# A change to a kernel

A Trainium2 kernel in raw Bass. Each change is traced through the code before it is run; then its result is given, and at the end why.

## The inputs

From the reference program:

~~~python
D_MODEL = 1024
BATCH = 1
SEQ = 512
DEPTH = 1
HEAD_DIM = 64
ATTN_HEADS = 8
ATTN_W = ATTN_HEADS * HEAD_DIM
CONV_W = 256
MEM_HEADS = 4
MEM_W = MEM_HEADS * HEAD_DIM
MIX_W = ATTN_W + CONV_W + MEM_W
N_MEM = 256
DILATED_PATTERNS = ((128, 1), (512, 4), (2048, 16))
ROPE_THETA = 500000.0
ROT_DIM = HEAD_DIM // 4
CONV_K = 31
FFN_CONV_K = 3
D_FF = 2816
IN_COLS = 3 * ATTN_W + 2 * CONV_W + MEM_W
SPLITS = (ATTN_W, 2 * ATTN_W, 3 * ATTN_W, 3 * ATTN_W + 2 * CONV_W)
NORM_EPS = 1e-6
NEG_INF = -1e30
DEPTH_2 = 2
FOX_HEADS = 8
NSA_HEADS = 8
NSA_KV_HEADS = 2
NSA_GROUP = NSA_HEADS // NSA_KV_HEADS
CMP_BLOCK = 32
CMP_STRIDE = 16
CMP_HIDDEN = 4 * HEAD_DIM
SEL_BLOCK = 64
SEL_TOPK = 16
WINDOW = 512
Q_BLOCK = 128
ROPE_DIM = HEAD_DIM // 4
D_FF_2 = 4 * D_MODEL
RMS_EPS = 1e-6
FORGET_BIAS_INIT = 3.0
FORCE_SCORE = 1e6
NEG_BIG = -1e30
FOX_W = FOX_HEADS * HEAD_DIM
NSA_W = NSA_HEADS * HEAD_DIM
KV_W = NSA_KV_HEADS * HEAD_DIM
D_IN = sum(SPLITS_2)
def setup_inputs(seed=0):
    out = dict(first_inputs(seed))
    for name, value in second_inputs(seed + 1).items():
        if name != "x":
            out[name + "_2"] = value
    return out
def setup_inputs(seed=0):
    import zlib
    import numpy as np
    out = dict(_drawn_inputs(seed))
    spreads = {}
    factors = {'mix_norm_g': 6.98,
     'mem_norm_g': 8.0,
     'q_norm_g': 8.0,
     'k_norm_g': 8.0,
     'mq_norm_g': 8.0,
     'mk_norm_g': 8.0,
     'conv_dw_b': 4.167,
     'conv_ln_g': 6.126,
     'conv_ln_b': 7.287,
     'ffn_norm_g': 3.717,
     'ffn_dw_b': 3.722,
     'norm_mix_2': 7.44,
     'b_forget_2': 5.378,
     'cmp_pos_2': 8.0,
     'cmp_b1_2': 8.0,
     'cmp_b2_2': 8.0,
     'norm_mlp_2': 3.831,
     'norm_final_2': 2.867}
    for name, (base, spread) in spreads.items():
        noise = np.random.default_rng([zlib.crc32(name.encode()), seed]).standard_normal(out[name].shape)
        drawn = base * np.exp(spread * noise) if base else spread * noise
        out[name] = __import__('jax').numpy.asarray(drawn.astype(out[name].dtype))
    for name, factor in factors.items():
        out[name] = (out[name] * factor).astype(out[name].dtype)
    return out
~~~

## The kernel

This version passes the check below. Parts that the changes do not touch are left out, as marked.

~~~python
import numpy as np
import concourse.bass as bass
from concourse import mybir
from contextlib import ExitStack
P = 128
S = 512
D = 1024
DC = D // P
HD = 64
NMEM = 256
CONV_K, CONV_W = 31, 256
HALO = CONV_K // 2
FF1, FF2 = 2816, 4096
LAYERS = 2
CMP_LEN, CMP_STEP = 32, 16
NCMP = (S - CMP_LEN) // CMP_STEP + 1
EPS = 1e-6
BIG = 1e30
TT = S // P
RING = 3
B_IN1, B_OUT1, B_UP1, B_DOWN1 = 0, 22, 30, 74
DOWN1_BLOCKS = 3
B_L = B_DOWN1 + DC * DOWN1_BLOCKS
IN1_ORDER = [("ga", 0), ("gg", 0), ("ga", 1), ("gg", 1), ("q", 0), ("v", 0), ("q", 1), ("v", 1), ("q", 2), ("v", 2),
             ("q", 3), ("v", 3), ("k", 0), ("km", 0), ("k", 1), ("km", 1), ("k", 2), ("vm", 0), ("k", 3), ("qm", 0),
             ("qm", 1), ("vm", 1)]
IN1_TAPS = [0] * 4 + [1] * 11 + [2] * 9
IN2, TURNS, GATES, BOTH, OUT2, UPDOWN = 0, 7, 31, 47, 55, 63
LAYER_BLOCKS = UPDOWN + 64
NBLOCKS = B_L + LAYERS * LAYER_BLOCKS
_PAR = [("mix_g", 8), ("mem_g", 8), ("ffn_g", 8), ("q_g", 1), ("k_g", 1), ("mq_g", 1), ("mk_g", 1),
        ("conv_w", 2 * CONV_K), ("conv_b", 2), ("ln_g", 2), ("ln_b", 2), ("ffn_w", 44 * 3),
        ("ffn_b", 44), ("inv_freq", 1), ("eps", 1), ("eps64", 1), ("norm_final", 8)]
for _l in range(LAYERS):
    _PAR += [(f"norm_mix{_l}", 8), (f"norm_mlp{_l}", 8), (f"fgate_b{_l}", 1), (f"pos_k{_l}", 16),
             (f"pos_v{_l}", 16), (f"b1_k{_l}", 2), (f"b1_v{_l}", 2), (f"b2_k{_l}", 1), (f"b2_v{_l}", P),
             (f"w2_k{_l}", 2 * P), (f"w2_v{_l}", P)]
PAR, _at = {}, 0
for _n, _w in _PAR:
    PAR[_n] = (_at, _w)
    _at += _w
NPAR = _at
def build(nc, xT, memT, positions, wstream, params, fconst, bconst, lncount, trig2, out):
    dt = mybir.dt
    f32, f32r, bf16 = dt.float32, dt.float32r, dt.bfloat16
    ALU, ACT, AX = mybir.AluOpType, mybir.ActivationFunctionType, mybir.AxisListType
    ctx = ExitStack()
    with ctx:
        KIB = 1024
        base = 16512
        def at(name, shape, dtype, offset):
            return nc.alloc_sbuf_tensor_at(name, [P, *shape], dtype, offset=base + offset)
        def sem(name):
            return ctx.enter_context(nc.semaphore(name))
# ... lines 55 to 60 left out
        R = 84 * KIB
        T = R + 88 * KIB
# ... lines 63 to 66 left out
        km = at("km", [2, 2, NMEM], f32, R + 36 * KIB)
# ... lines 68 to 93 left out
        qb = at("qb", [4, S], f32, R + 32 * KIB)
        ksw = at("ksw", [2, 2, S], f32, R + 40 * KIB)
        vsw = at("vsw", [2, TT, P], f32, R + 48 * KIB)
        kc = at("kc", [2, NCMP], f32, R + 52 * KIB)
# ... lines 98 to 120 left out
        sq = at("sq", [2, S], f32, T)
        rt = at("rt", [S], f32, T + 4 * KIB)
        ri = at("ri", [S], f32, T + 6 * KIB)
        tmp = at("tmp", [3, S], f32, T + 8 * KIB)
# ... lines 125 to 134 left out
        Q = T + 16 * KIB
# ... lines 136 to 143 left out
        cols = at("cols", [4, 64], f32, Q + 32)
        cmpc = at("cmpc", [4, TT, 8], f32, Q + 32 + 1024)
        assert base + Q + 64 + 1024 + 512 <= nc.sbuf_usable_end
        ident, rot, headmean, mean1024, mean256 = (fc[:, i * P:(i + 1) * P] for i in range(5))
# ... lines 148 to 152 left out
        def pcol(name, i=0, n=1):
            a = PAR[name][0] + i
            return par[:, a:a + n]
        ps = [ctx.enter_context(nc.psum_tensor(f"bank{i}", [P, S], f32)) for i in range(8)]
        w_loaded = [sem(f"w_loaded{i}") for i in range(RING)]
        zero_set, w_rounded, w_split, blocks_done = sem("zero_set"), sem("w_rounded"), sem("w_split"), sem("blocks_done")
        x_loaded = [sem(f"x_loaded{n}") for n in range(4)]
        mem_loaded, par_loaded, mask_loaded, pos_loaded, lnc_loaded = (
            sem(n) for n in ("mem_loaded", "par_loaded", "mask_loaded", "pos_loaded", "lnc_loaded"))
        norm_sq, norm_sum, norm_rt, norm_full, norm_hi, norm_lo = (
            sem(n) for n in ("norm_sq", "norm_sum", "norm_rt", "norm_full", "norm_hi", "norm_lo"))
        norm_acc, norm_ri, norm_row = sem("norm_acc"), sem("norm_ri"), sem("norm_row")
        act_took, dve_took, dve_chain, act_chain = (
            sem(n) for n in ("act_took", "dve_took", "dve_chain", "act_chain"))
        qk_sq, qk_sum, qk_rt = sem("qk_sq"), sem("qk_sum"), sem("qk_rt")
        rotated, roped, v_turned, v_kept = sem("rotated"), sem("roped"), sem("v_turned"), sem("v_kept")
        trig_angle, trig_ready = sem("trig_angle"), sem("trig_ready")
        scored, row_min, row_exp, p_turned, p_kept, pv_done, o_kept = (
            sem(n) for n in ("scored", "row_min", "row_exp", "p_turned", "p_kept", "pv_done", "o_kept"))
        conv_taps, ln_sum, ln_centred, ln_sq, ln_rt, ln_full, ln_hi, ln_lo = (
            sem(n) for n in ("conv_taps", "ln_sum", "ln_centred", "ln_sq", "ln_rt", "ln_full", "ln_hi", "ln_lo"))
        o_turned, o_hi, o_lo = sem("o_turned"), sem("o_hi"), sem("o_lo")
        ff_lin, ff_silu, ff_full, ff_hi, ff_lo = (
            sem(n) for n in ("ff_lin", "ff_silu", "ff_full", "ff_hi", "ff_lo"))
        mix_full, mix_rounded, mix_split = sem("mix_full"), sem("mix_rounded"), sem("mix_split")
        fg_turned, fg_abs, fg_exp, fg_log, fg_cum, fg_parts = (
            sem(n) for n in ("fg_turned", "fg_abs", "fg_exp", "fg_log", "fg_cum", "fg_parts"))
# ... lines 180 to 184 left out
        tiles, taken = [], {"act": 0, "dve": 0}
        TAKER = {"q": "dve", "k": "dve", "qm": "dve", "km": "dve", "v": "act", "vm": "act", "ga": "dve",
                 "gg": "act", "add": "dve", "fg": "dve", "fu": "dve", "cp": "act", "kz": "act",
                 "gate": "act", "qr": "act", "kr": "act", "cmp": "act", "w1": "act", "sig": "act",
                 "fox": "dve", "nsa": "dve", "relu": "act"}
        def tile(kind, i, block, n, bank=None):
            who = TAKER[kind]
            taken[who] += 1
            tiles.append((kind, i, block, n, len(tiles) % 4 if bank is None else bank, who, taken[who]))
            return len(tiles) - 1
        IN1 = []
# ... lines 196 to 204 left out
        LIN = []
# ... lines 206 to 222 left out
        def filled(t):
            return tiles[t][2] + tiles[t][3]
        def took(t):
            return (act_took if tiles[t][5] == "act" else dve_took), tiles[t][6]
        NORM_AFTER = {2: OUT1, 3: DN1, 4: LIN[0]["out"], 5: LIN[0]["down1"], 6: LIN[1]["out"], 7: LIN[1]["down1"]}
        NORM_G = {0: "mix_g", 1: "mem_g", 2: "ffn_g", 3: "norm_mix0", 4: "norm_mlp0", 5: "norm_mix1",
                  6: "norm_mlp1", 7: "norm_final"}
        U1 = [("b1", h, t) for h in range(8) for t in range(TT)] + [("mem", h, t) for h in range(4) for t in range(TT)]
        UF = [("fox", h, t) for h in range(8) for t in range(TT)]
        UN = [(k, h, t) for k in ("sel", "win") for h in range(8) for t in range(TT)]
# ... lines 233 to 238 left out
        NU = len(units)
        def width(u):
            kind, _, t = units[u][:3]
            return S if kind == "b1" else NMEM if kind == "mem" else P * (t + 1)
        def turn_bank(u1, c):
            return (u1 + c) % 3 if c < 3 else c
        LN_AT, TURN_AT = 33, (38, 40, 42, 44)
        LIN_OF = {FIRST["fox", l]: l for l in range(LAYERS)}
        RUNS = [(RING, B_L + TURNS), (B_L + TURNS + 24, B_L + LAYER_BLOCKS + TURNS),
# ... lines 248 to 250 left out
        def _(sp):
# ... lines 252 to 255 left out
            sp.dma_start(mem_x[:, :, :], memT).then_inc(mem_loaded, 16)
            def load(slot, b, unsplit_before=False):
                if unsplit_before:
                    sp.wait_ge(blocks_done, b + (1 - RING))
                else:
                    sp.wait_ge(w_split, b + (1 - RING))
                sp.dma_start(w_raw[:, slot, :], wstream[b]).then_inc(w_loaded[slot], 16)
            for b0, b1 in RUNS:
                with sp.Fori(0, (b1 - b0) // RING) as turn:
# ... lines 265 to 273 left out
        def _(pool):
            def split(slot, loads, b, first=False):
                pool.wait_ge(w_loaded[slot], loads * 16)
                if not first:
                    pool.wait_ge(blocks_done, b + (1 - RING))
                nc.gpsimd.tensor_tensor(w_hi[:, slot, :], w_raw[:, slot, :], zeros,
                                        ALU.add).then_inc(w_rounded, 1)
                pool.wait_ge(w_rounded, b + 1)
                nc.gpsimd.tensor_tensor(w_lo[:, slot, :], w_raw[:, slot, :], w_hi[:, slot, :].bitcast(f32),
                                        ALU.subtract).then_inc(w_split, 1)
# ... lines 284 to 306 left out
        def _(pe):
# ... lines 308 to 328 left out
            def linear_w1(t):
                kind, n, block_, _, bank, _, _ = tiles[t]
                pe.wait_ge(*took(last_on_bank[bank]))
                last_on_bank[bank] = t
                for c in range(16):
                    b_, j = block_ + c // 8, c % 8
                    if j == 0:
                        pe.wait_ge(w_split, b_ + 1)
                    mm = nc.tensor.matmul(ps[bank][:, 0:2 * NCMP], w_raw[:, b_ % RING, j * P:(j + 1) * P],
                                          cmp_g[:, n // 2, c * 2 * NCMP:(c + 1) * 2 * NCMP], start=c == 0, stop=c == 15)
                    if j == 7:
                        mm.then_inc(blocks_done, 1)
# ... lines 341 to 354 left out
            def norm_spread(n, cols_=S):
                pe.wait_ge(norm_ri, n + 1)
                for t in range(cols_ // P):
                    col = ri[:, t:t + 1]
                    mm = nc.tensor.matmul(ps[7][:, t * P:(t + 1) * P], bass.AP(col.tensor, col.offset, [col.ap[0], [0, P]]),
                                          ident, start=True, stop=True)
                mm.then_inc(norm_row, 1)
            def norm(n):
                norm_mean(n)
                norm_spread(n)
            def linear_pair(ta, tb, ready):
                for c in range(DC):
                    linear(ta, hn_hi, hn_lo, S, DC, ready, part=(c, c + 1))
                    linear(tb, hn_hi, hn_lo, S, DC, part=(c, c + 1))
            def turn_tile(src, bank, n, rows=P):
                for t in range(n):
                    mm = nc.tensor.transpose(ps[bank][:, t * rows:(t + 1) * rows], src[0:rows, t * P:(t + 1) * P],
                                             ident[0:rows, 0:rows])
                return mm
            def rotate(n, src, cols_=S):
                if n:
                    pe.wait_ge(roped, n)
                nc.tensor.matmul(ps[5][:, 0:cols_], rot, src, start=True, stop=True).then_inc(rotated, 1)
            def turn_out(src, bank):
                for t in range(TT):
                    mm = nc.tensor.transpose(ps[bank][:, t * P:(t + 1) * P], src[:, t, :], ident)
                mm.then_inc(o_turned, 1)
            def attend(u0, u1, gates_from=None, gate_tiles=()):
                for i in range(u0, u1 + 4):
# ... lines 384 to 438 left out
                    if gates_from is not None and i >= u1:
                        c = i - u1
                        if c == 3:
                            pe.wait_ge(*took(gate_tiles[-1]))
                        turn_out(oa[:, :, c * P:(c + 1) * P], turn_bank(u1, c))
            def between1(i):
# ... lines 445 to 463 left out
                        mm = nc.tensor.transpose(ps[3][:, t * P:(t + 1) * P], o1[:, t, c * P:(c + 1) * P], ident)
                    mm.then_inc(o_turned, 1)
            def compressed(u0, n):
                t, step = n // 8, n % 8
                done = TT * LIN_OF[u0] + t
                if step == 1:
                    if t == 0:
                        pe.wait_ge(cmp_kept, 2 * (LIN_OF[u0] + 1))
                        pe.wait_ge(*took(last_on_bank[3]))
                    else:
                        pe.wait_ge(c_o, done)
                    nc.tensor.matmul(ps[3][:, 0:8 * NCMP], identb, cmask[:, t, :], start=True, stop=False)
                    for slot in range(8):
                        mm = nc.tensor.matmul(ps[3][:, slot * NCMP:(slot + 1) * NCMP], qb[:, slot % 4, t * P:(t + 1) * P],
                                              kc[:, slot // 4, :], start=False, stop=slot == 7)
                    mm.then_inc(c_scored, 1)
                if step == 4:
                    pe.wait_ge(c_prob, done + 1)
                    for g in range(2):
                        mm = nc.tensor.transpose(ps[3][:, g * P:(g + 1) * P],
                                                 cprob[:, 4 * g:4 * g + 4, :].rearrange("p a b -> p (a b)"), ident)
                    mm.then_inc(c_turned, 1)
                if step == 6:
                    pe.wait_ge(c_kept, done + 1)
                    for g in range(2):
                        mm = nc.tensor.matmul(ps[3][:, g * 256:(g + 1) * 256], cprobT[:, g * P:(g + 1) * P],
                                              vbd[:, g, :], start=True, stop=True)
                    mm.then_inc(c_pv, 1)
            def turn_outputs(n0, sources):
                for n, src in enumerate(sources):
                    k = n0 + n
                    if n >= 2:
                        pe.wait_ge(o_lo, k - 1)
                    for t in range(TT):
                        mm = nc.tensor.transpose(ps[4 + n % 2][:, t * P:(t + 1) * P], src[:, t, :], ident)
                    mm.then_inc(o_turned, 1)
            pe.wait_ge(par_loaded, 32)
            norm(0)
            qk, rope_n, v_n = {}, {}, {}
            for t in IN1:
                k = tiles[t][0]
                if k in ("q", "k", "qm", "km"):
                    qk[t] = len(qk)
                if k in ("q", "k"):
                    rope_n[t] = len(rope_n)
                if k in ("v", "vm"):
                    v_n[t] = len(v_n)
            for i in range(len(IN1) + 2):
                if i < len(IN1):
                    t = IN1[i]
                    if tiles[t][0] in ("km", "vm"):
                        linear(t, mn_hi, mn_lo, NMEM, DC, (norm_lo, DC) if tiles[t][:2] == ("km", 0) else None)
                    elif i == 0:
                        linear_pair(t, IN1[1], (norm_lo, 0))
                        norm_mean(1, NMEM)
                    elif i == 2:
                        linear(t, hn_hi, hn_lo, S, DC, part=(0, 2))
                        norm_spread(1, NMEM)
                        linear(t, hn_hi, hn_lo, S, DC, part=(2, DC))
                    elif i > 2:
                        linear(t, hn_hi, hn_lo, S, DC)
                if 0 <= i - 1 < len(IN1):
                    t = IN1[i - 1]
                    kind, w = tiles[t][0], NMEM if tiles[t][0] in ("km", "vm") else S
                    if t in qk:
                        pe.wait_ge(qk_sq, qk[t] + 1)
                        if qk[t]:
                            pe.wait_ge(qk_rt, qk[t])
                        nc.tensor.matmul(ps[4][:, 0:w], headmean, sq[:, qk[t] % 2, 0:w], start=True,
                                         stop=True).then_inc(qk_sum, 1)
                    if t in v_n:
                        pe.wait_ge(*took(t))
                        if v_n[t]:
                            pe.wait_ge(v_kept, v_n[t])
                        turn_tile(vt1[:, v_n[t] % 2, :], 6, w // P).then_inc(v_turned, 1)
                if 0 <= i - 2 < len(IN1) and IN1[i - 2] in rope_n:
                    t = IN1[i - 2]
                    pe.wait_ge(*took(t))
                    rotate(rope_n[t], tmp[:, rope_n[t] % 2, :])
            pe.wait_ge(dve_took, tiles[IN1_LAST["dve"]][6])
            pe.wait_ge(act_took, tiles[IN1_LAST["act"]][6])
            pe.wait_ge(v_kept, len(v_n))
            pe.wait_ge(roped, len(rope_n))
            attend(0, len(U1))
            pe.wait_ge(p_kept, len(U1))
            pe.wait_ge(o_kept, len(U1))
            turn_outputs(4, [o1[:, :, c * P:(c + 1) * P] for c in (4, 5)])
            pe.wait_ge(o_lo, 4)
            linear(OUT1[0], mix_hi, mix_lo, S, DC, part=(0, 4))
            pe.wait_ge(ln_lo, 2)
# ... lines 554 to 564 left out
            for l in range(LAYERS):
# ... lines 566 to 569 left out
                for i in range(len(jobs) + 2):
# ... lines 571 to 580 left out
                    if 0 <= i - 1 < len(jobs):
                        t = jobs[i - 1]
                        kind = tiles[t][0]
                        if kind in ("qr", "kr"):
                            pe.wait_ge(*took(t))
                            rotate(roped_n, tmp[:, roped_n % 2, :])
                            roped_n += 1
                        if kind == "v":
                            pe.wait_ge(*took(t))
                            pe.wait_ge(v_kept, v_done)
                            turn_tile(sq[:, v_done % 2, :], 6, TT).then_inc(v_turned, 1)
                            v_done += 1
                        if kind == "gate":
                            pe.wait_ge(*took(t))
                            turn_tile(fgs[:, :], 4, TT, 32).then_inc(fg_turned, 1)
                    if 0 <= i - 2 < len(jobs) and tiles[jobs[i - 2]][0] == "gate":
                        pe.wait_ge(fg_log, l + 1)
# ... lines 598 to 600 left out
                        mm.then_inc(fg_cum, 1)
                pe.wait_ge(*took(ph["cmp"][1]))
                pe.wait_ge(fg_parts, l + 1)
                for g in range(2):
# ... lines 605 to 607 left out
                mm.then_inc(cmp_out, 1)
                pe.wait_ge(*took(ph["cmp"][3]))
                pe.wait_ge(v_kept, v_done)
                for g in range(2):
# ... lines 612 to 617 left out
                nc.tensor.matmul(ps[5][:, 0:2 * NCMP], rot, t1[:, 0:2 * NCMP], start=True,
                                 stop=True).then_inc(cmp_rot, 1)
                for n in (0, 1, 2):
                    pe.wait_ge(*took(last_on_bank[n]))
                pe.wait_ge(cmp_kept, 2 * (l + 1))
                pe.wait_ge(v_kept, v_done)
# ... lines 624 to 650 left out
        def _(act):
            A = nc.scalar.activation
# ... lines 653 to 655 left out
            def norm(n, src, hi, cols_=S):
                for c in range(DC):
# ... lines 658 to 663 left out
                    elif n:
                        act.wait_ge(norm_sum, n)
                    A(sq[:, c % 2, 0:cols_], src[:, c, :], ACT.Square).then_inc(norm_sq, 1)
                act.wait_ge(norm_sum, n + 1)
                if n == 0:
                    act.wait_ge(par_loaded, 32)
                A(rt[:, 0:cols_ // P], ps[7][:, 0:cols_ // P], ACT.Sqrt, bias=pcol("eps")).then_inc(norm_rt, 1)
                if hi is None:
                    return
                for c in range(DC):
                    act.wait_ge(norm_full, DC * n + c + 1)
                    A(hi[:, c, :], tmp[:, c % 3, 0:cols_], ACT.Copy).then_inc(norm_hi, 1)
            def attend(u0, u1, gates_from=None, gate_tiles=()):
                for i in range(u0, u1 + 2):
# ... lines 678 to 682 left out
                    if g is not None and g >= 0 and (i - gates_from) % 4 == 0:
                        t = gate_tiles[g]
                        act.wait_ge(blocks_done, filled(t))
                        if g == 0:
                            act.wait_ge(pv_done, gates_from)
                        A(sg[:, g, :], ps[3][:, :], ACT.Exp, scale=-1.0).then_inc(act_took, 1)
                    j = i - 2
                    if j >= u0:
                        w = width(j)
                        act.wait_ge(p_turned, j + 1)
                        A(pT[:, j % 3, 0:w], ps[4 + j % 2][:, 0:w], ACT.Copy).then_inc(p_kept, 1)
                    if i < u1:
                        kind, w = units[i][0], width(i)
                        act.wait_ge(row_min, i + 1)
                        src = srow[:, i % 2, :] if kind == "b1" else ps[i % 3][:, 0:w]
                        A(prow[:, i % 3, 0:w], src, ACT.Exp, scale=-1.0, bias=cols[:, 0, i % 64:i % 64 + 1],
                          accum_out=cols[:, 1, i % 64:i % 64 + 1]).then_inc(row_exp, 1)
            def between1(i):
                if i == LN_AT + 2:
                    for c in range(2):
                        act.wait_ge(ln_centred, c + 1)
                        A(sqc[:, c, :], conv_acc[:, c, :], ACT.Square).then_inc(ln_sq, 1)
                if i == LN_AT + 4:
                    act.wait_ge(ln_sum, 2)
                    A(lnr[:, :], ps[3][:, :], ACT.Sqrt, bias=pcol("eps")).then_inc(ln_rt, 1)
                if i - 1 in TURN_AT:
                    c = TURN_AT.index(i - 1)
                    act.wait_ge(o_turned, c + 1)
                    A(mix_hi[:, c, :], ps[3][:, :], ACT.Copy).then_inc(o_hi, 1)
            def compressed(u0, n):
                t, step = n // 8, n % 8
                done = TT * LIN_OF[u0] + t
                if step == 3:
# ... lines 716 to 718 left out
                    A(cprob[:, :, 0:NCMP], crow[:, 0:8 * NCMP].rearrange("p (h n) -> p h n", h=8), ACT.Exp,
                      scale=-1.0).then_inc(c_exp, 1)
                if step == 5:
                    act.wait_ge(c_turned, done + 1)
                    if t:
                        act.wait_ge(c_pv, done)
                    A(cprobT[:, :], ps[3][:, 0:256], ACT.Copy).then_inc(c_kept, 1)
            def keep_turned(n0, dests, banks):
                for n, d in enumerate(dests):
                    act.wait_ge(o_turned, n0 + n + 1)
                    A(d, ps[banks[n]][:, :], ACT.Copy).then_inc(o_hi, 1)
            norm(0, x, hn_hi)
            act.dma_start(lnc[:, :, :], lncount).then_inc(lnc_loaded, 16)
            act.dma_start(bc[:, :], bconst).then_inc(mask_loaded, 16)
            act.wait_ge(mem_loaded, 16)
            norm(1, mem_x, mn_hi, NMEM)
            act.wait_ge(trig_angle, 1)
            A(sin1[:, :], angle[:, 0, :], ACT.Sin).then_inc(trig_ready, 1)
            A(cos1[:, :], angle[:, 1, :], ACT.Sin).then_inc(trig_ready, 1)
            e_of, v_of, e, v = {}, {}, 0, 0
            for t in IN1:
                if tiles[t][0] in ("q", "k", "qm", "km"):
                    e_of[t] = e; e += 1
                if tiles[t][0] in ("v", "vm"):
                    v_of[t] = v; v += 1
            last_normed = None
            for i in range(len(IN1) + 1):
                if i < len(IN1):
                    t = IN1[i]
                    kind, _, _, _, bank = tiles[t][:5]
                    w = NMEM if kind in ("km", "vm") else S
                    act.wait_ge(blocks_done, filled(t))
                    if t in e_of:
                        if e_of[t] >= 2:
                            act.wait_ge(qk_sum, e_of[t] - 1)
                        A(sq[:, e_of[t] % 2, 0:w], ps[bank][:, 0:w], ACT.Square).then_inc(qk_sq, 1)
                    elif t in v_of:
                        if v_of[t] >= 2:
                            act.wait_ge(v_turned, v_of[t] - 1)
                        A(vt1[:, v_of[t] % 2, 0:w], ps[bank][:, 0:w], ACT.Copy).then_inc(act_took, 1)
                    elif kind == "gg":
                        if tiles[t][1]:
                            act.wait_ge(*took(IN1[i - 3]))
                        A(tmp[:, 2, :], ps[bank][:, :], ACT.Sigmoid).then_inc(act_took, 1)
                if i >= 1:
                    t = IN1[i - 1]
                    kind, idx = tiles[t][:2]
                    w = NMEM if kind in ("km", "vm") else S
                    if t in e_of:
                        act.wait_ge(qk_sum, e_of[t] + 1)
                        if last_normed is not None:
                            act.wait_ge(*took(last_normed))
                        last_normed = t
                        q_like = kind in ("q", "qm")
                        A(rt[:, 0:w], ps[4][:, 0:w], ACT.Sqrt, scale=64.0 if q_like else 1.0,
                          bias=pcol("eps64" if q_like else "eps")).then_inc(qk_rt, 1)
                    if t in v_of:
                        act.wait_ge(v_turned, v_of[t] + 1)
                        d = (v1[:, :, idx * P:(idx + 1) * P] if kind == "v" else vm[:, :, idx * P:(idx + 1) * P])
                        A(d, ps[6][:, 0:w].rearrange("p (t n) -> p t n", n=P), ACT.Copy).then_inc(v_kept, 1)
            attend(0, len(U1))
            for c in range(2):
                act.wait_ge(ln_full, c + 1)
                A(lny[:, c, :], lny[:, c, :], ACT.Silu, bias=pcol("ln_b", c)).then_inc(act_chain, 1)
                act.wait_ge(act_chain, c + 1)
                A(mix_hi[:, 4 + c, :], lny[:, c, :], ACT.Copy).then_inc(ln_hi, 1)
            keep_turned(4, [mix_hi[:, c, :] for c in (6, 7)], (4, 5))
            norm(2, x, hn_hi)
            for j in range(22):
                for k in range(2):
# ... lines 789 to 793 left out
                    A(yrow[:, (2 * j + k) % 4, :], ps[tiles[t][4]][:, :], ACT.Identity, scale=pcol("ffn_w", 3 * ch + 1),
                      bias=pcol("ffn_b", ch)).then_inc(ff_lin, 1)
                act.wait_ge(*took(UP1[2 * j]))
                A(yrow[:, (2 * j) % 4, :], yrow[:, (2 * j) % 4, :], ACT.Silu).then_inc(ff_silu, 1)
                act.wait_ge(ff_full, j + 1)
                A(hid1_hi[:, j, :], tmp[:, j % 3, :], ACT.Copy).then_inc(ff_hi, 1)
            roped_n, v_done, turned = 8, 6, 6
            for l in range(LAYERS):
# ... lines 802 to 806 left out
                for i in range(len(jobs) + 1):
                    if i < len(jobs):
# ... lines 809 to 815 left out
                        elif kind == "cp":
                            A(qa[:, idx, :], src[:, :], ACT.Copy, scale=-0.125).then_inc(act_took, 1)
                        elif kind == "kz":
                            A(ka[0:64, idx, 0, :], src[0:64, :], ACT.Copy)
                            A(ka[64:128, idx, 1, :], src[64:128, :], ACT.Copy).then_inc(act_took, 1)
                        elif kind == "v":
                            vi = v_done + idx
                            act.wait_ge(v_turned, vi - 1)
                            A(sq[:, vi % 2, :], src[:, :], ACT.Copy).then_inc(act_took, 1)
                        elif kind == "gate":
                            A(fgs[0:32, :], src[0:32, :], ACT.Identity, bias=par[0:32, PAR[f"fgate_b{l}"][0]:PAR[f"fgate_b{l}"][0] + 1]).then_inc(act_took, 1)
                        elif kind in ("qr", "kr"):
                            rn = roped_n + idx + (4 if kind == "kr" else 0)
                            act.wait_ge(roped, rn - 1)
                            A(tmp[:, rn % 2, :], src[:, :], ACT.Copy,
                              scale=-0.125 if kind == "qr" else 1.0).then_inc(act_took, 1)
                        elif kind == "cmp":
                            if idx:
# ... lines 834 to 838 left out
                    if i >= 1:
                        t = jobs[i - 1]
                        kind, idx = tiles[t][:2]
                        if kind == "v":
                            vi = v_done + idx
                            act.wait_ge(v_turned, vi + 1)
                            d = va[:, :, idx * P:(idx + 1) * P] if idx < 4 else vsw[:, idx - 4, :, :]
                            A(d, ps[6][:, :].rearrange("p (t n) -> p t n", n=P), ACT.Copy).then_inc(v_kept, 1)
                        if kind == "gate":
                            act.wait_ge(fg_abs, l + 1)
                            A(z32[:, 2, :, :], z32[:, 1, :, :], ACT.Exp, scale=-1.0).then_inc(fg_exp, 1)
                roped_n += 6
                v_done += 6
# ... lines 852 to 856 left out
                for m in range(DC):
                    act.wait_ge(mix_full, DC * l + m + 1)
                    A(mx_hi[:, m, :], tmp[:, m % 3, :], ACT.Copy).then_inc(mix_rounded, 1)
                norm(4 + 2 * l, x, hn_hi)
                for half in range(2):
                    for i, t in enumerate(ph[f"up{half}"]):
# ... lines 863 to 867 left out
                        A(tmp[:, n % 3, :], ps[tiles[t][4]][:, :], ACT.Relu).then_inc(act_took, 1)
                        act.wait_ge(*took(t))
                        A(hid_hi[:, i, :], tmp[:, n % 3, :], ACT.Square).then_inc(ff_hi, 1)
            norm(7, x, None)
# ... lines 872 to 876 left out
        def _(dve):
            V = nc.vector
            chain = [0]
            def link(ins):
                chain[0] += 1
                ins.then_inc(dve_chain, 1)
                dve.wait_ge(dve_chain, chain[0])
            def norm_add(n, c, cols_=S):
                dve.wait_ge(norm_sq, DC * n + c + 1)
                if c > 1:
                    dve.wait_ge(norm_acc, (DC - 2) * n + c - 1)
                V.tensor_tensor(acc[:, 0:cols_], sq[:, 0, 0:cols_] if c == 1 else acc[:, 0:cols_],
                                sq[:, c % 2, 0:cols_], ALU.add).then_inc(norm_acc, 1)
            def norm(n, src, hi, lo, cols_=S):
                dve.wait_ge(norm_rt, n + 1)
                V.reciprocal(ri[:, 0:cols_ // P], rt[:, 0:cols_ // P]).then_inc(norm_ri, 1)
                dve.wait_ge(norm_row, n + 1)
                for c in range(DC + 1):
                    if c < DC:
# ... lines 896 to 898 left out
                        V.scalar_tensor_tensor(out=d, in0=src[:, c, :], scalar=pcol(NORM_G[n], c), in1=ps[7][:, 0:cols_],
                                               op0=ALU.mult, op1=ALU.mult).then_inc(norm_full if hi is not None else out_full, 1)
                    if c and hi is not None:
                        dve.wait_ge(norm_full, DC * n + c)
                        dve.wait_ge(norm_hi, DC * n + c)
                        V.tensor_tensor(lo[:, c - 1, :], tmp[:, (c - 1) % 3, 0:cols_], hi[:, c - 1, :].bitcast(f32),
                                        ALU.subtract).then_inc(norm_lo, 1)
            taps = [0]
            def conv_tap():
                n = taps[0]
                if n == 2 * CONV_K:
                    return
                taps[0] += 1
                c, k = n % 2, n // 2
                src, w = conv_in[:, c, k:k + S], pcol("conv_w", c * CONV_K + k)
                if k == 0:
                    ins = V.tensor_scalar(conv_acc[:, c, :], src, w, pcol("conv_b", c), ALU.mult, ALU.add)
                else:
                    dve.wait_ge(conv_taps, n - 1)
                    ins = V.scalar_tensor_tensor(out=conv_acc[:, c, :], in0=src, scalar=w, in1=conv_acc[:, c, :],
                                                 op0=ALU.mult, op1=ALU.add)
                ins.then_inc(conv_taps, 1)
            def between1(i):
                if i < LN_AT:
                    conv_tap()
                if i == LN_AT + 1:
                    dve.wait_ge(ln_sum, 1)
                    for c in range(2):
                        V.tensor_tensor(conv_acc[:, c, :], conv_acc[:, c, :], ps[3][:, :], ALU.subtract).then_inc(ln_centred, 1)
# ... lines 928 to 964 left out
            def attend(u0, u1, gates_from=None, gate_tiles=()):
                for i in range(u0, u1 + 4):
                    g = None if gates_from is None else (i - gates_from - 1) // 4 - 1
                    if g is not None and 0 <= g < len(gate_tiles) - 1:
                        quarter = (i - gates_from - 1) % 4
                        if quarter == 0:
                            dve.wait_ge(*took(gate_tiles[g]))
                            link(V.tensor_scalar(sg[:, g, :], sg[:, g, :], 1.0, None, ALU.add))
                        part = slice(quarter * P, (quarter + 1) * P)
# ... lines 974 to 1011 left out
            def keep_turned(n0, pairs, banks):
                for n, (hi, lo) in enumerate(pairs):
                    dve.wait_ge(o_hi, n0 + n + 1)
                    V.tensor_tensor(lo, ps[banks[n]][:, :], hi.bitcast(f32), ALU.subtract).then_inc(o_lo, 1)
            def add_residual(ts_, n=None):
                for m, t in enumerate(ts_):
                    dve.wait_ge(blocks_done, filled(t))
                    V.tensor_tensor(x[:, m, :], ps[tiles[t][4]][:, :], x[:, m, :], ALU.add).then_inc(dve_took, 1)
                    if n is not None and m >= 2:
                        norm_add(n, m - 1)
# ... lines 1022 to 1027 left out
            TWO_PI = 2 * np.pi
# ... lines 1029 to 1031 left out
            MAGIC = 12582912.0
            PI = 3.1415925
# ... lines 1034 to 1048 left out
            for c in range(1, DC - 1):
                norm_add(1, c, NMEM)
            norm(1, mem_x, mn_hi, mn_lo, NMEM)
            V.memset(km[64:128, :, 0, :], 0.0)
            V.memset(km[0:64, :, 1, :], 0.0)
            V.memset(conv_in[:, :, 0:HALO], 0.0)
            V.memset(conv_in[:, :, HALO + S:], 0.0)
            normed, roped_n = [], 0
            for t in IN1:
                if tiles[t][0] in ("q", "k", "qm", "km"):
                    normed.append(t)
            rope_list = [t for t in normed if tiles[t][0] in ("q", "k")]
            for i in range(len(IN1) + 2):
                if i == 3:
                    dve.wait_ge(trig_ready, 2)
                    V.memset(k1[64:128, :, 0, :], 0.0)
                    link(V.memset(k1[0:64, :, 1, :], 0.0))
                if i < len(IN1) and tiles[IN1[i]][0] == "gg":
                    dve.wait_ge(*took(IN1[i]))
                    c = tiles[IN1[i]][1]
                    V.tensor_tensor(conv_in[:, c, HALO:HALO + S], ps[tiles[IN1[i - 1]][4]][:, :], tmp[:, 2, :],
                                    ALU.mult).then_inc(dve_took, 1)
                if 0 <= i - 1 < len(IN1) and IN1[i - 1] in normed:
                    t = IN1[i - 1]
                    kind, idx, _, _, bank = tiles[t][:5]
                    w = NMEM if kind == "km" else S
                    e = normed.index(t)
                    dve.wait_ge(qk_rt, e + 1)
                    link(V.reciprocal(ri[:, 0:w], rt[:, 0:w]))
                    src = ps[bank]
                    def scaled(d, rows, g):
                        return V.scalar_tensor_tensor(out=d, in0=src[rows, 0:w], scalar=g, in1=ri[rows, 0:w],
                                                      op0=ALU.mult, op1=ALU.mult)
                    everyone = slice(0, P)
                    if kind == "q":
                        scaled(tmp[:, rope_list.index(t) % 2, :], everyone, neg_g[:, 0:1]).then_inc(dve_took, 1)
                    elif kind == "k":
                        scaled(tmp[:, rope_list.index(t) % 2, :], everyone, pcol("k_g")).then_inc(dve_took, 1)
                    elif kind == "qm":
                        scaled(qm[:, idx, :], everyone, neg_g[:, 1:2]).then_inc(dve_took, 1)
                    else:
                        g_ = PAR["mk_g"][0]
                        scaled(km[0:64, idx, 0, :], slice(0, 64), par[0:64, g_:g_ + 1])
                        scaled(km[64:128, idx, 1, :], slice(64, 128), par[64:128, g_:g_ + 1]).then_inc(dve_took, 1)
                for _ in range(IN1_TAPS[i]):
                    conv_tap()
                if 0 <= i - 2 < len(IN1) and IN1[i - 2] in rope_list:
                    t = IN1[i - 2]
                    kind, idx = tiles[t][:2]
                    n = rope_list.index(t)
                    a_ = tmp[:, n % 2, :]
                    dve.wait_ge(*took(t))
                    if n:
                        dve.wait_ge(roped, n)
                    link(V.tensor_tensor(t1[:, :], a_, cos1[:, :], ALU.mult))
                    dve.wait_ge(rotated, n + 1)
                    link(V.tensor_tensor(a_, ps[5][:, :], sin1[:, :], ALU.mult))
                    if kind == "q":
                        V.tensor_tensor(q1[:, idx, :], t1[:, :], a_, ALU.add).then_inc(roped, 1)
                    else:
# ... lines 1109 to 1119 left out
            for j in range(22):
                for k in range(2):
# ... lines 1122 to 1126 left out
                    V.scalar_tensor_tensor(out=y[:, 0:S - 1], in0=src[:, 1:S], scalar=pcol("ffn_w", 3 * ch + 2),
                                           in1=y[:, 0:S - 1], op0=ALU.mult, op1=ALU.add).then_inc(dve_took, 1)
                dve.wait_ge(*took(UP1[2 * j + 1]))
                dve.wait_ge(ff_silu, j + 1)
                V.tensor_tensor(tmp[:, j % 3, :], yrow[:, (2 * j) % 4, :], yrow[:, (2 * j + 1) % 4, :],
# ... lines 1132 to 1138 left out
            for l in range(LAYERS):
# ... lines 1140 to 1151 left out
                for i in range(len(jobs) + 2):
                    if i < len(jobs) and tiles[jobs[i]][0] == "cmp":
                        kv = tiles[jobs[i]][1]
                        dve.wait_ge(*took(jobs[i]))
                        for g in range(2):
                            src = cmp_t[:, g, 0:1]
# ... lines 1158 to 1266 left out
def _blocks(w, chunks=8):
    k, m = w.shape
    kc_, mt_ = k // P, m // P
    w = w.reshape(kc_, P, mt_, P).transpose(2, 1, 0, 3)
    pad = -kc_ % 8
    if pad:
        w = np.concatenate([w, np.zeros((mt_, P, pad, P), w.dtype)], axis=2)
    return w.reshape(mt_, P, (kc_ + pad) // 8, 1024).transpose(0, 2, 1, 3).reshape(-1, P, 1024)
# ... lines 1275 to 1277 left out
    at = {"ga": (glu, 0, 256), "gg": (glu, 128, 256), "q": (w, 0, P), "k": (w, 512, P), "v": (w, 1024, P),
          "qm": (w, 2048, P), "km": (kvm, 0, P), "vm": (kvm, 256, P)}
    out = []
    for kind, n in IN1_ORDER:
        a, first, step = at[kind]
# ... lines 1283 to 1309 left out
    def put(name, a):
        at, w = PAR[name]
        par[:a.shape[0], at:at + w] = a
    def chunks(v):
        return v.reshape(-1, P).T
# ... lines 1315 to 1346 left out
def _inv_freq():
    f = np.float32
    return np.power(f(500000.0), -np.arange(0, 16, 2, dtype=f) / f(16)).astype(f)
# ... lines 1350 to 1357 left out
    headmean = (p[:, None] // HD == p[None, :] // HD).astype(f) / HD
# ... lines 1359 to 1384 left out
def kernel(**inputs):
# ... lines 1386 to 1397 left out
    aps = [nc.dram_tensor(n, a.shape, mybir.dt.from_np(a.dtype), kind="ExternalInput").ap() for n, a in arrays.items()]
    out = nc.dram_tensor("out", (P, DC, S), mybir.dt.float32, kind="ExternalOutput").ap()
# ... lines 1400 to 1403 left out
~~~

## The check

Each version is built for the chip and then run in the instruction-level simulator with its race detector on. The run must end, and the outputs must be finite and agree with the reference within bounds. A version can fail by a data race, a semaphore race, a deadlock, NaN or inf, wrong values, a read of memory that it has not written, or a refusal by the build. The simulator fills memory that was never written with NaN and refuses most reads of bytes that still belong to an earlier tile.

## Change 1, to the kernel above

~~~diff
--- before.py
+++ after.py
@@ -24,7 +24,7 @@
 IN1_ORDER = [("ga", 0), ("gg", 0), ("ga", 1), ("gg", 1), ("q", 0), ("v", 0), ("q", 1), ("v", 1), ("q", 2), ("v", 2),
              ("q", 3), ("v", 3), ("k", 0), ("km", 0), ("k", 1), ("km", 1), ("k", 2), ("vm", 0), ("k", 3), ("qm", 0),
              ("qm", 1), ("vm", 1)]
-IN1_TAPS = [0] * 4 + [1] * 11 + [2] * 9
+IN1_TAPS = [0] * 4 + [2] * 20 + [0]
 IN2, TURNS, GATES, BOTH, OUT2, UPDOWN = 0, 7, 31, 47, 55, 63
 LAYER_BLOCKS = UPDOWN + 64
 NBLOCKS = B_L + LAYERS * LAYER_BLOCKS
@@ -164,7 +164,8 @@
         norm_acc, norm_ri, norm_row = sem("norm_acc"), sem("norm_ri"), sem("norm_row")
         act_took, dve_took, dve_chain, act_chain = (
             sem(n) for n in ("act_took", "dve_took", "dve_chain", "act_chain"))
-        qk_sq, qk_sum, qk_rt = sem("qk_sq"), sem("qk_sum"), sem("qk_rt")
+        qk_sq, qk_sum, qk_rt, qk_ri, qk_wide, qk_row = (
+            sem(n) for n in ("qk_sq", "qk_sum", "qk_rt", "qk_ri", "qk_wide", "qk_row"))
         rotated, roped, v_turned, v_kept = sem("rotated"), sem("roped"), sem("v_turned"), sem("v_kept")
         trig_angle, trig_ready = sem("trig_angle"), sem("trig_ready")
         scored, row_min, row_exp, p_turned, p_kept, pv_done, o_kept = (
@@ -473,9 +474,9 @@
                     else:
                         pe.wait_ge(c_o, done)
                     nc.tensor.matmul(ps[3][:, 0:8 * NCMP], identb, cmask[:, t, :], start=True, stop=False)
-                    for slot in range(8):
-                        mm = nc.tensor.matmul(ps[3][:, slot * NCMP:(slot + 1) * NCMP], qb[:, slot % 4, t * P:(t + 1) * P],
-                                              kc[:, slot // 4, :], start=False, stop=slot == 7)
+                    for pair in range(4):
+                        both = ps[3][:, 0:8 * NCMP].rearrange("p (g s n) -> p g s n", g=2, s=4)[:, :, pair, :]
+                        mm = nc.tensor.matmul(both, qb[:, pair, t * P:(t + 1) * P], kc[:, :, :], start=False, stop=pair == 3)
                     mm.then_inc(c_scored, 1)
                 if step == 4:
                     pe.wait_ge(c_prob, done + 1)
@@ -508,7 +509,8 @@
                     rope_n[t] = len(rope_n)
                 if k in ("v", "vm"):
                     v_n[t] = len(v_n)
-            for i in range(len(IN1) + 2):
+            qk_order = list(qk)
+            for i in range(len(IN1) + 3):
                 if i < len(IN1):
                     t = IN1[i]
                     if tiles[t][0] in ("km", "vm"):
@@ -529,15 +531,24 @@
                         pe.wait_ge(qk_sq, qk[t] + 1)
                         if qk[t]:
                             pe.wait_ge(qk_rt, qk[t])
-                        nc.tensor.matmul(ps[4][:, 0:w], headmean, sq[:, qk[t] % 2, 0:w], start=True,
-                                         stop=True).then_inc(qk_sum, 1)
+                        for c in range(w // P):
+                            mm = nc.tensor.matmul(ps[4][:, 2 * c:2 * c + 2], sq[:, qk[t] % 2, c * P:(c + 1) * P],
+                                                  headmean[:, 0:P:HD], start=True, stop=True)
+                        mm.then_inc(qk_sum, 1)
                     if t in v_n:
                         pe.wait_ge(*took(t))
                         if v_n[t]:
                             pe.wait_ge(v_kept, v_n[t])
                         turn_tile(vt1[:, v_n[t] % 2, :], 6, w // P).then_inc(v_turned, 1)
-                if 0 <= i - 2 < len(IN1) and IN1[i - 2] in rope_n:
+                if 0 <= i - 2 < len(IN1) and IN1[i - 2] in qk:
                     t = IN1[i - 2]
+                    e, w = qk[t], NMEM if tiles[t][0] == "km" else S
+                    pe.wait_ge(qk_wide, e + 1)
+                    if e:
+                        pe.wait_ge(*took(qk_order[e - 1]))
+                    turn_tile(tmp[:, 2, :], 7, w // P).then_inc(qk_row, 1)
+                if 0 <= i - 3 < len(IN1) and IN1[i - 3] in rope_n:
+                    t = IN1[i - 3]
                     pe.wait_ge(*took(t))
                     rotate(rope_n[t], tmp[:, rope_n[t] % 2, :])
             pe.wait_ge(dve_took, tiles[IN1_LAST["dve"]][6])
@@ -741,7 +752,6 @@
                     e_of[t] = e; e += 1
                 if tiles[t][0] in ("v", "vm"):
                     v_of[t] = v; v += 1
-            last_normed = None
             for i in range(len(IN1) + 1):
                 if i < len(IN1):
                     t = IN1[i]
@@ -766,12 +776,18 @@
                     w = NMEM if kind in ("km", "vm") else S
                     if t in e_of:
                         act.wait_ge(qk_sum, e_of[t] + 1)
-                        if last_normed is not None:
-                            act.wait_ge(*took(last_normed))
-                        last_normed = t
+                        if e_of[t] >= 2:
+                            act.wait_ge(qk_ri, e_of[t] - 1)
                         q_like = kind in ("q", "qm")
-                        A(rt[:, 0:w], ps[4][:, 0:w], ACT.Sqrt, scale=64.0 if q_like else 1.0,
+                        n8 = 2 * w // P
+                        A(rt[:, 8 * (e_of[t] % 2):8 * (e_of[t] % 2) + n8], ps[4][:, 0:n8], ACT.Sqrt, scale=64.0 if q_like else 1.0,
                           bias=pcol("eps64" if q_like else "eps")).then_inc(qk_rt, 1)
+                        act.wait_ge(qk_ri, e_of[t] + 1)
+                        if e_of[t]:
+                            act.wait_ge(qk_row, e_of[t])
+                        col = ri[:, 8 * (e_of[t] % 2):8 * (e_of[t] % 2) + n8]
+                        A(tmp[:, 2, 0:w].rearrange("p (n d) -> p n d", d=HD),
+                          bass.AP(col.tensor, col.offset, [col.ap[0], [1, n8], [0, HD]]), ACT.Copy).then_inc(qk_wide, 1)
                     if t in v_of:
                         act.wait_ge(v_turned, v_of[t] + 1)
                         d = (v1[:, :, idx * P:(idx + 1) * P] if kind == "v" else vm[:, :, idx * P:(idx + 1) * P])
@@ -1058,7 +1074,7 @@
                 if tiles[t][0] in ("q", "k", "qm", "km"):
                     normed.append(t)
             rope_list = [t for t in normed if tiles[t][0] in ("q", "k")]
-            for i in range(len(IN1) + 2):
+            for i in range(len(IN1) + 3):
                 if i == 3:
                     dve.wait_ge(trig_ready, 2)
                     V.memset(k1[64:128, :, 0, :], 0.0)
@@ -1070,14 +1086,17 @@
                                     ALU.mult).then_inc(dve_took, 1)
                 if 0 <= i - 1 < len(IN1) and IN1[i - 1] in normed:
                     t = IN1[i - 1]
+                    e, n8 = normed.index(t), 4 if tiles[t][0] == "km" else 8
+                    dve.wait_ge(qk_rt, e + 1)
+                    V.reciprocal(ri[:, 8 * (e % 2):8 * (e % 2) + n8], rt[:, 8 * (e % 2):8 * (e % 2) + n8]).then_inc(qk_ri, 1)
+                if 0 <= i - 2 < len(IN1) and IN1[i - 2] in normed:
+                    t = IN1[i - 2]
                     kind, idx, _, _, bank = tiles[t][:5]
                     w = NMEM if kind == "km" else S
-                    e = normed.index(t)
-                    dve.wait_ge(qk_rt, e + 1)
-                    link(V.reciprocal(ri[:, 0:w], rt[:, 0:w]))
+                    dve.wait_ge(qk_row, normed.index(t) + 1)
                     src = ps[bank]
                     def scaled(d, rows, g):
-                        return V.scalar_tensor_tensor(out=d, in0=src[rows, 0:w], scalar=g, in1=ri[rows, 0:w],
+                        return V.scalar_tensor_tensor(out=d, in0=src[rows, 0:w], scalar=g, in1=ps[7][rows, 0:w],
                                                       op0=ALU.mult, op1=ALU.mult)
                     everyone = slice(0, P)
                     if kind == "q":
@@ -1092,8 +1111,8 @@
                         scaled(km[64:128, idx, 1, :], slice(64, 128), par[64:128, g_:g_ + 1]).then_inc(dve_took, 1)
                 for _ in range(IN1_TAPS[i]):
                     conv_tap()
-                if 0 <= i - 2 < len(IN1) and IN1[i - 2] in rope_list:
-                    t = IN1[i - 2]
+                if 0 <= i - 3 < len(IN1) and IN1[i - 3] in rope_list:
+                    t = IN1[i - 3]
                     kind, idx = tiles[t][:2]
                     n = rope_list.index(t)
                     a_ = tmp[:, n % 2, :]
~~~

### Trace

1. Hunks in order.
 - `IN1_TAPS` goes from `[0]*4+[1]*11+[2]*9` to `[0]*4+[2]*20+[0]`: the number of DVE conv taps per iteration, touching `conv_in`, `conv_acc`, `conv_taps`.
 - New semaphores `qk_ri`, `qk_wide`, `qk_row`.
 - `compressed` step 1: four matmuls, each writing a strided [2, 31] output in `ps[3]`, in place of eight.
 - PE: the loop runs `len(IN1) + 3` trips. The head mean goes to `ps[4][:, 0:8]`, a new `turn_tile(tmp[:, 2, :], 7, ...)` fills bank 7, and `rotate` runs one trip later.
 - ACT: `last_normed` is removed. Sqrt writes 8 columns of `rt` by parity, and a broadcast copy of `ri` goes to `tmp[:, 2]`.
 - DVE: `reciprocal` on 8 columns at i-1, `scaled` at i-2 reading `ps[7]`, rope at i-3.

2. Tap counts. `IN1_ORDER` has 22 entries, so the DVE loop makes 25 trips; 4+20+1 = 25, so the index stays in range. The old list had 24 entries for 24 trips. Old taps: 11+18 = 29, plus 33 in `between1` (i < `LN_AT`), is 62 = 2 * 31. The new list gives 40 in the loop; the rest come later and `if n == 2 * CONV_K: return` stops the surplus. The total is right.

3. Which data do the first taps read? `c, k = n % 2, n // 2`: tap 0 reads `conv_in[:, 0, 0:512]`, tap 1 reads `conv_in[:, 1, 0:512]`. The interiors are written by the `gg` branch: channel 0 at i=1, channel 1 at i=3, each a `V.tensor_tensor(conv_in[:, c, HALO:HALO + S], ...)` with `.then_inc(dve_took, 1)`.

4. DVE instructions at i=3, in order: `dve.wait_ge(trig_ready, 2)`, memset of `k1`, `link(V.memset(k1[0:64, :, 1, :], 0.0))` with its wait, `dve.wait_ge(*took(IN1[3]))` (an `act_took` wait), then the write of `conv_in[:, 1, 15:527]`. `IN1[2]` is `ga`, so there is no reciprocal; taps are 0. At i=4: `IN1[4]` is `q`, so no `gg`; `IN1[3]` is `gg`, not in `normed`; `IN1[2]` and `IN1[1]` are not normed or in `rope_list`. Taps are now 2.

5. Is tap 0 ordered after its data? The channel 0 write at i=1 and the halo memsets lie before the link at i=3, whose wait follows a later completion on the strict FIFO Vector queue. Tap 0 is covered.

6. Is tap 1 ordered after the channel 1 write? For k == 0 the branch is `ins = V.tensor_scalar(conv_acc[:, c, :], src, w, pcol("conv_b", c), ...)` with no wait; `dve.wait_ge(conv_taps, n - 1)` belongs to the `else`. Between the i=3 write and tap 1 stands only tap 0, also without a wait. Nothing waits on `dve_took` or `dve_chain` there. Elements 15 to 511 of channel 1 are written and then read with no semaphore between.

7. Was it ordered before? Old i=4 had one tap, channel 0. Tap 1 came at i=5, after `IN1[4]` = q0 ran `link(V.reciprocal(ri[:, 0:w], rt[:, 0:w]))`, which waits on a DVE completion after the `gg` write. The old schedule therefore supplied the order; the new one both moves tap 1 to i=4 and drops that link.

8. Does one intervening operation excuse it? The Trainium skill (VectorE: DVE Perf Modes) says the drain does not make a same-engine read-after-write safe, though it measured that one intervening DVE op removed the stale read on silicon. The check asks for an ordering. The kernel's own code waits even across an intervening op: tap n waits for tap n-2 through `conv_taps`, and `norm` waits on `norm_full` for c-1 after issuing c. The intervening tap 0 carries no wait, so a race detector that goes by semaphores sees an unordered pair.

9. Later taps. Tap 2 waits `conv_taps >= 1`, tap 3 waits `>= 2`; at i=5 tap 3 therefore follows tap 1, itself after the `gg` write in the queue. Only tap 1's read is exposed.

10. `ri` and `rt` parity. ACT sqrt e waits `qk_ri >= e-1`, so reciprocal e-2 has read that half of `rt`. Reciprocal e waits `qk_rt >= e+1`; sqrt e follows widen e-2 in the strict FIFO of ACT, so `ri`'s half is free. The dropped `last_normed` wait is replaced.

11. `tmp[:, 2]`. Widen e waits `qk_row >= e` before overwriting what the transpose e-1 reads. For e=0, `qk_ri >= 1` follows the `gg1` read of `tmp[:, 2]` on DVE. PE waits `qk_wide >= e+1` before reading. Closed.

12. Bank 7. Transpose e waits `took(qk_order[e - 1])`, so the previous `scaled` has read it. For e=0, `qk_wide` 1 follows `qk_ri` 1, after all of norm(1) on DVE. `scaled` waits `qk_row`. It has one PSUM tensor pair now: `src` in `ps[bank]` and `in1` in `ps[7]`. The skill's PSUM page says a VectorE instruction may take at most one tensor input from PSUM; given two, the second is read as zeros with no error. `in0=src[rows, 0:w]` and `in1=ps[7][rows, 0:w]` are both PSUM, so this is a second fault.

13. How would that second fault show? If the builder or simulator enforces the rule, it is refusal; if it models the zeros, wrong q and k; if it models neither, nothing. The skill says trn2 reports no error, and the skill does not state a compile check. Is there a precedent? The printed `norm` reads `src[:, c, :]` from SBUF with `ps[7]`; the `gg` product reads one bank and `tmp`; `add_residual` reads one bank and `x`. The printed passing code keeps to one PSUM input everywhere, so no line shows that two are accepted.

14. Head mean. `sq` chunk as stationary and `headmean[:, 0:P:HD]` as two moving columns give [token, head]; columns 2c, 2c+1, and the [8, 64] broadcast transposed by 128 give row h*64+d. Values are right. km uses 4 columns, w=256. `compressed`: column (g*4+pair)*31 with `qb[pair]`, `kc[g]` equals old slot mapping.

15. Progress. Bank reuse at tile t+4 needs scaled t, whose turn is at PE trip t+2. No cycle.

16. Weighing. Two faults stand: the unordered read of `conv_in[:, 1]` by tap 1 (certain on every schedule if same-engine pairs need semaphores), and two PSUM inputs to `scalar_tensor_tensor`. A build refusal would come first if a check existed, but none is shown. Between the two run-time effects, the detector stops at i=4, before the first `scaled` at i=6. The forecast is a data race, with refusal or wrong values as the alternatives.

Verdict before the run: it fails with a data race (chance of passing: 7 in 100).

### Result

The version was refused by the build.

~~~text
AssertionError: scalar_tensor_tensor: in0 and in1 cannot both be in PSUM; an instruction reads at most one non-scalar input from PSUM (copy one to SBUF first)
  line 1419, in kernel: build(nc, *aps, out)
  line 892, in build: @block.vector
  line 1103, in _: scaled(tmp[:, rope_list.index(t) % 2, :], everyone, neg_g[:, 0:1]).then_inc(dve_took, 1)
  line 1099, in scaled: return V.scalar_tensor_tensor(out=d, in0=src[rows, 0:w], scalar=g, in1=ps[7][rows, 0:w],
~~~

## Trying a fix

Step 12 found the refused operands: the message's line 1099 is `scaled`, with `in0=src[rows, 0:w]` from `ps[bank]` and `in1=ps[7][rows, 0:w]`; line 1103 is its q call. Multiplying in two instructions gives each one PSUM input. Step 6's unordered tap 1 also needs a wait.

~~~diff
--- before.py
+++ after.py
@@ -1085,4 +1085,5 @@
                     V.tensor_tensor(conv_in[:, c, HALO:HALO + S], ps[tiles[IN1[i - 1]][4]][:, :], tmp[:, 2, :],
                                     ALU.mult).then_inc(dve_took, 1)
+                    dve.wait_ge(*took(IN1[i - 1]))
                 if 0 <= i - 1 < len(IN1) and IN1[i - 1] in normed:
                     t = IN1[i - 1]
@@ -1097,6 +1098,6 @@
                     src = ps[bank]
                     def scaled(d, rows, g):
-                        return V.scalar_tensor_tensor(out=d, in0=src[rows, 0:w], scalar=g, in1=ps[7][rows, 0:w],
-                                                      op0=ALU.mult, op1=ALU.mult)
+                        link(V.tensor_scalar(d, src[rows, 0:w], g, None, ALU.mult))
+                        return V.tensor_tensor(d, d, ps[7][rows, 0:w], ALU.mult)
                     everyone = slice(0, P)
                     if kind == "q":
~~~

Each multiply now reads one bank, and `link` orders the intermediate in `d` before it is read again. Only the final product raises `dve_took`, so its counts stand. The wait after the `gg` product names the `ga` tile's count, 1 or 2, which that product itself supplies, and it orders tap 1. No space is added. The dtype of `qm` is not printed, and an untried race in the new bank 7 pipeline or the strided score output remains possible, but success is likelier. Chance of passing: 80 in 100.

The patched version passed the check.

The run confirms that the two-instruction product builds and that the whole change then passes, though the patched version was not run on a chip. The patch cures the refusal by giving each multiply one PSUM input. It gives up the single fused multiply and holds the Vector queue at each `link`. The wait after the `gg` product was not tested alone: no run showed a race there, so that hunk is not proven. Another place for it is the `k == 0` branch of `conv_tap`.

## Why change 1 failed

The rule that decides the case is the build's own: one instruction reads at most one non-scalar input from PSUM. The PSUM page of the Trainium skill states the same limit for VectorE. Before the change the rows of reciprocals were computed in `ri`, an SBUF buffer, so the projection's bank was the only PSUM operand of `scaled`.

On a chip. The build refuses this version, so no program exists and nothing reaches a chip.

The trace in hindsight. Step 12 found the two PSUM operands and the rule. Step 13 then left refusal as one of three effects, and step 16 ranked it below the race because "none is shown". Step 16 grants that a refusal would come first if a check existed, then sets it aside and compares only i=4 with i=6 of the run. A stated operand rule, broken by operands whose memories are fixed when the instruction is built, already supported a refusal by the build.

The race of steps 4 to 8, tap 1 reading `conv_in[:, 1]` with no wait after the `gg` write, was never reached by a run. The printed lines support it, since that tap has no wait of its own. The patched version closes it with `dve.wait_ge(*took(IN1[i - 1]))` after the `gg` product, so its pass does not show whether the detector would have reported the pair.

To carry over. When a change moves an operand of a two-tensor Vector instruction from SBUF to PSUM, check the memory of the other tensor input. A visible breach of an operand rule that the build checks should rank ahead of any race, since the build can refuse it before anything runs.
